# A change to a kernel

A Trainium2 kernel in Tile for eight cores. Each change is traced through the code before it is run; then its result is given, and at the end why.

## The inputs

From the reference program:

~~~python
D_MODEL = 2048
BATCH = 1
SEQ = 256
DEPTH = 2
D_CONV = D_MODEL // 2
CONV_WIDTH = 31
D_POOL = D_MODEL // 2
POOL_WINDOWS = (2, 4, 8, 16)
POOL_GROUP = D_POOL // len(POOL_WINDOWS)
D_SHORT = D_MODEL
SHORT_WIDTH = 3
D_FF = -(-8 * D_MODEL // (3 * 256)) * 256
N_EVEN = (DEPTH + 1) // 2
N_ODD = DEPTH // 2
EPS = 1e-6
kernel_name = 'hybrid_conformer_pool_shortconv_block'
_drawn_inputs = setup_float32
def setup_float32(seed: int = 0) -> dict:
    key = jax.random.key(0)
    ks = jax.random.split(key, 20)
    d = D_MODEL
    x = jax.random.normal(ks[0], (BATCH, SEQ, d), jnp.float32)
    mix_norm_e = 1.0 + 0.02 * jax.random.normal(ks[1], (N_EVEN, d), jnp.float32)
    w_in_e = _normal(ks[2], (N_EVEN, d, 2 * D_CONV + D_POOL), d)
    conv_w_e = _normal(ks[3], (N_EVEN, CONV_WIDTH, D_CONV), CONV_WIDTH)
    conv_b_e = 0.02 * jax.random.normal(ks[4], (N_EVEN, D_CONV), jnp.float32)
    ln_g_e = 1.0 + 0.02 * jax.random.normal(ks[5], (N_EVEN, D_CONV), jnp.float32)
    ln_b_e = 0.02 * jax.random.normal(ks[6], (N_EVEN, D_CONV), jnp.float32)
    w_pool_e = _normal(ks[7], (N_EVEN, len(POOL_WINDOWS), POOL_GROUP, POOL_GROUP), POOL_GROUP)
    pool_scale_e = 1.0 + 0.02 * jax.random.normal(ks[8], (N_EVEN, D_POOL), jnp.float32)
    w_out_e = _normal(ks[9], (N_EVEN, D_CONV + D_POOL, d), D_CONV + D_POOL)
    mix_norm_o = 1.0 + 0.02 * jax.random.normal(ks[10], (N_ODD, d), jnp.float32)
    w_in_o = _normal(ks[11], (N_ODD, d, 3 * D_SHORT), d)
    conv_w_o = _normal(ks[12], (N_ODD, SHORT_WIDTH, D_SHORT), SHORT_WIDTH)
    w_out_o = _normal(ks[13], (N_ODD, D_SHORT, d), D_SHORT)
    ffn_norm = 1.0 + 0.02 * jax.random.normal(ks[14], (DEPTH, d), jnp.float32)
    w_gate = _normal(ks[15], (DEPTH, d, D_FF), d)
    w_up = _normal(ks[16], (DEPTH, d, D_FF), d)
    w_down = _normal(ks[17], (DEPTH, D_FF, d), D_FF)
    final_norm = 1.0 + 0.02 * jax.random.normal(ks[18], (d,), jnp.float32)
    return {'x': x, 'mix_norm_e': mix_norm_e, 'w_in_e': w_in_e, 'conv_w_e': conv_w_e,
            'conv_b_e': conv_b_e, 'ln_g_e': ln_g_e, 'ln_b_e': ln_b_e, 'w_pool_e': w_pool_e,
            'pool_scale_e': pool_scale_e, 'w_out_e': w_out_e, 'mix_norm_o': mix_norm_o,
            'w_in_o': w_in_o, 'conv_w_o': conv_w_o, 'w_out_o': w_out_o, 'ffn_norm': ffn_norm,
            'w_gate': w_gate, 'w_up': w_up, 'w_down': w_down, 'final_norm': final_norm}
def setup_float32(seed=0):
    import zlib
    import numpy as np
    out = dict(_drawn_inputs(seed))
    spreads = {}
    factors = {'mix_norm_e': 2.921,
     'ln_g_e': 19.951,
     'ln_b_e': 21.259,
     'pool_scale_e': 4.055,
     'mix_norm_o': 2.696,
     'ffn_norm': 2.831,
     'final_norm': 8.082,
     'conv_b_e': 4.981}
    for name, (base, spread) in spreads.items():
        noise = np.random.default_rng([zlib.crc32(name.encode()), seed]).standard_normal(out[name].shape)
        drawn = base * np.exp(spread * noise) if base else spread * noise
        out[name] = __import__('jax').numpy.asarray(drawn.astype(out[name].dtype))
    for name, factor in factors.items():
        out[name] = (out[name] * factor).astype(out[name].dtype)
    return out
def setup_inputs():
    return {k: jnp.asarray(v).astype(jnp.bfloat16) for k, v in setup_float32(0).items()}
~~~

## The kernel

This version passes the check below.

~~~python
import numpy as np
import concourse.bass as bass
from concourse import mybir
BF = mybir.dt.bfloat16
F32 = mybir.dt.float32
ALU = mybir.AluOpType
ACT = mybir.ActivationFunctionType
S8 = ("core_a", "core_b", "hbm")
T = 128
EPS = 1e-6
IN_FLIGHT = 1 << 20
def input_shard_spec():
    return {
        "conv_w_e": (None, None, S8),
        "conv_b_e": (None, S8),
        "ln_g_e": (None, S8),
        "ln_b_e": (None, S8),
        "w_out_e": (None, None, S8),
        "mix_norm_o": (None, S8),
        "conv_w_o": (None, None, S8),
        "w_out_o": (None, None, S8),
        "ffn_norm": (None, S8),
        "w_gate": (None, None, S8),
        "w_up": (None, None, S8),
        "w_down": (None, None, S8),
        "final_norm": (S8,),
    }
def _bands():
    t = np.arange(256)
    out = np.zeros((8, 128, 2, 256), np.float32)
    for r in range(8):
        w = (2, 4, 8, 16)[r // 2]
        cnt = np.minimum(t + 1, w).astype(np.float32)
        src, dst = t[:, None], t[None, :]
        b = ((src <= dst) & (src > dst - w)) / cnt[None, :] - (src == dst)
        out[r] = b.reshape(2, 128, 256).transpose(1, 0, 2)
    return out
def kernel(tc, ins, outs):
    nc = tc.nc
    out = outs[0]
    import ml_dtypes
    bands = nc.inline_tensor(_bands().astype(ml_dtypes.bfloat16), name="pool_bands")
    ident_d = nc.inline_tensor(np.eye(128).astype(ml_dtypes.bfloat16), name="ident_bf")
    identf_d = nc.inline_tensor(np.eye(128).astype(np.float32), name="ident_f32")
    pid = nc.sync.partition_id()
    I32 = mybir.dt.int32
    def rsqrt(pool, y, x, shape):
        t = pool.tile(shape, F32, name=f"rsq{shape[1]}")
        nc.vector.tensor_scalar(y.bitcast(I32), x.bitcast(I32), -0.5, float(0x5F376908), op0=ALU.mult, op1=ALU.add)
        for c in (1.5008789, 1.5000006):
            nc.vector.scalar_tensor_tensor(t[:], y, -0.5, y, op0=ALU.mult, op1=ALU.mult)
            nc.vector.tensor_tensor(t[:], t[:], x, op=ALU.mult)
            nc.vector.scalar_tensor_tensor(y, t[:], c, y, op0=ALU.add, op1=ALU.mult)
    loads = []
    def wload(o, i):
        ins_ = nc.sync.dma_start(out=o, in_=i)
        size = 2 * int(np.prod(o.shape))
        ahead = size
        for prev, psize in reversed(loads):
            ahead += psize
            if ahead > IN_FLIGHT + psize:
                tc.add_manual_dep(
                    ins_.ins,
                    prev.ins.name,
                    mybir.DependencyInfo(mybir.DependencyClass.Sync, mybir.DependencyReason.DATA),
                    reason="pace weight loads",
                )
                break
        loads.append((ins_, size))
        return ins_
    with (
        tc.sbuf_pool(name="keep", bufs=1) as keep,
        tc.sbuf_pool(name="tmp", bufs=2) as tmp,
        tc.psum_pool(name="psA", bufs=4) as psA,
        tc.psum_pool(name="psB", bufs=2) as psB,
        tc.psum_pool(name="psC", bufs=2) as psC,
    ):
        ident = keep.tile([128, 128], BF, name="ident")
        identf = keep.tile([128, 128], F32, name="identf")
        ones = keep.tile([128, 128], BF, name="ones")
        ones8 = keep.tile([8, 128], F32, name="ones8")
        ones8s = keep.tile([8, 128], F32, name="ones8s")
        epst = keep.tile([128, 1], F32, name="epst")
        spinw = keep.tile([128, 128], BF, name="spinw")
        warm = keep.tile([128, 1], F32, name="warm")
        vec1 = keep.tile([128, 16], F32, name="vec1")
        vrow1 = keep.tile([16, 128], BF, name="vrow1")
        veca = keep.tile([128, 31], F32, name="veca")
        vrowa = keep.tile([31, 128], BF, name="vrowa")
        NV = 23
        vrow = keep.tile([NV, 128], BF, name="vrow")
        vec = keep.tile([128, NV], F32, name="vec")
        gfin = keep.tile([128, 256], BF, name="gfin")
        h = [keep.tile([128, 2, T], F32, name=f"h{s}") for s in range(2)]
        hg = [keep.tile([128, 2, T], F32, name=f"hg{s}") for s in range(2)]
        htok = [hg[s][:].rearrange("p j t -> p (j t)") for s in range(2)]
        statr = [keep.tile([8, 2 * T], F32, name=f"statr{s}") for s in range(2)]
        pr = [keep.tile([128, 8, T], BF, name=f"pr{s}") for s in range(2)]
        ar = [keep.tile([128, 8, T], BF, name=f"ar{s}") for s in range(2)]
        hr = [[keep.tile([128, 8, 2 * T], BF, name=f"hr0_{s}") for s in range(2)],
              [keep.tile([128, 8, 2 * T + 2], BF, name=f"hr1_{s}") for s in range(2)]]
        hr.append(hr[0])
        sr = [[keep.tile([8, T], F32, name=f"sr{l}_{s}") for s in range(2)] for l in range(3)]
        fsr = [keep.tile([128, 8, 2], F32, name=f"fsr{s}") for s in range(2)]
        g0r = [keep.tile([128, 8, 3 * T], BF, name=f"g0r{s}") for s in range(2)]
        g1r = [keep.tile([128, 8, 2 * T], BF, name=f"g1r{s}") for s in range(2)]
        ghr = [keep.tile([128, 4, T], BF, name=f"ghr{s}") for s in range(2)]
        yr = [[pr[s], ar[s]] for s in range(2)]
        fr = hr[1]
        shared = [*statr, *pr, *ar, *hr[0], *hr[1], *sr[0], *sr[1], *sr[2], *g0r, *g1r, *ghr, *fsr]
        gu0 = keep.tile([128, 16, 2, 384], BF, name="gu0")
        gu1 = keep.tile([128, 16, 2, 320], BF, name="gu1")
        wd = keep.tile([128, 8, 5, 256], BF, name="wd")
        wdh = keep.tile([128, 4, 256], BF, name="wdh")
        wo_e = keep.tile([128, 16, 256], BF, name="wo_e")
        sem_at = [0]
        NSEM = 40
        with tc.collective(
            replica_groups=[list(range(8))], shared_outs=[t[:] for t in shared], sems=NSEM
        ) as cc, tc.manual_schedule(engines={mybir.EngineType.PE, mybir.EngineType.Pool, mybir.EngineType.DVE, mybir.EngineType.Activation}):
            def bcast(dst, src, pattern, **kw):
                sem = cc.sems[sem_at[0]]
                sem_at[0] += 1
                inc = cc.remote_dma_broadcast_einops(dst, src, remote_sem=sem, repeat=pattern, **kw)
                cc.wait_inc(sem, inc, acquire=[dst])
            with tc.sbuf_pool(name="early", bufs=1) as early:
                xt = [early.tile([128, 2048], BF, name=f"xt{s}") for s in range(2)]
                xo = early.tile([128, 2, 256], BF, name="xo")
                xT = [early.tile([128, 16, T], BF, name=f"xT{s}") for s in range(2)]
                diag = early.tile([128, 31, 128], BF, name="diag")
                wv = early.tile([128, 16, 128], BF, name="wv")
                wg = early.tile([128, 16, 128], BF, name="wg")
                wb = early.tile([128, 16, 128], BF, name="wb")
                wp = early.tile([128, 4, 2, 256], BF, name="wp")
                band = early.tile([128, 2, 256], BF, name="band")
                aext = early.tile([128, 30 + 256], BF, name="aext")
                bt = [early.tile([128, 128], BF, name=f"bt{s}") for s in range(2)]
                p2 = [xT[s][:, 0:8, :] for s in range(2)]
                x2 = ins["x"][0]
                win = ins["w_in_e"][0]
                def winsec(base):
                    return win[:, bass.ds(pid * 128 + base, 128)].rearrange("(k p) c -> p k c", p=128)
                sc, gp = nc.scalar, nc.gpsimd
                for q in range(2):
                    wload(xt[0][:, 1024 * q:1024 * q + 1024], x2[0:128, 1024 * q:1024 * q + 1024])
                sc.dma_start(out=ident[:], in_=ident_d[:])
                sc.dma_start(out=vrow1[:], in_=ins["mix_norm_e"][0].rearrange("(a b) -> a b", b=128))
                sc.dma_start(out=vrowa[:], in_=ins["conv_w_e"][0])
                nc.vector.memset(spinw[:], 0.0)
                nc.vector.memset(epst[:], EPS)
                nc.vector.memset(warm[:], 0.0)
                sc.activation(warm[:], warm[:], ACT.Sigmoid)
                gp.dma_start(out=vrow[0:1, :], in_=ins["conv_b_e"][:])
                gp.dma_start(out=vrow[1:2, :], in_=ins["ln_g_e"][:])
                gp.dma_start(out=vrow[2:3, :], in_=ins["ln_b_e"][:])
                gp.dma_start(out=vrow[3:11, :], in_=ins["pool_scale_e"][0].rearrange("(a b) -> a b", b=128))
                gp.dma_start(out=vrow[11:15, :], in_=ins["ffn_norm"].rearrange("l (a b) -> (l a) b", b=128))
                gp.dma_start(out=vrow[15:17, :], in_=ins["mix_norm_o"][0].rearrange("(a b) -> a b", b=128))
                gp.dma_start(out=vrow[17:23, :], in_=ins["conv_w_o"][0].rearrange("k (a b) -> (k a) b", b=128))
                wload(wg[:], winsec(1024))
                wload(wv[:], winsec(0))
                wload(xt[1][:], x2[128:256, :])
                wload(wb[:], winsec(2048))
                wload(band[:], bands[bass.ds(pid, 1)].rearrange("o p s t -> (o p) s t"))
                wload(xo[:], x2[:, bass.ds(pid * 256, 256)].rearrange("(s p) c -> p s c", p=128))
                wload(wp[:], ins["w_pool_e"][0].rearrange("g (i p) c -> p g i c", p=128))
                woe = ins["w_out_e"][0].rearrange("(k p) c -> p k c", p=128)
                for k0 in (8, 12, 0, 4):
                    wload(wo_e[:, k0:k0 + 4, :], woe[:, k0:k0 + 4, :])
                def load_gu(l):
                    g_ = ins["w_gate"][l].rearrange("(k p) c -> p k c", p=128)
                    u_ = ins["w_up"][l].rearrange("(k p) c -> p k c", p=128)
                    for k0, k1 in ((0, 4), (4, 7), (7, 10), (10, 13), (13, 16)):
                        ks = slice(k0, k1)
                        wload(gu0[:, ks, 0, :], g_[:, ks, 0:384])
                        wload(gu0[:, ks, 1, :], u_[:, ks, 0:384])
                    for q in range(4):
                        ks = slice(4 * q, 4 * q + 4)
                        wload(gu1[:, ks, 0, :], g_[:, ks, 384:704])
                        wload(gu1[:, ks, 1, :], u_[:, ks, 384:704])
                def load_d(l):
                    d_ = ins["w_down"][l]
                    for r in range(8):
                        wload(wd[:, r, :, :], d_[704 * r:704 * r + 640, :].rearrange("(t p) c -> p t c", p=128))
                    dh = d_.rearrange("(r q) c -> r q c", q=704)[:, 640:704, :]
                    for a in range(4):
                        wload(wdh[:, a, :], dh[:, 16 * a:16 * a + 16, :])
                load_gu(0)
                load_d(0)
                nc.sync.dma_start(out=identf[:], in_=identf_d[:])
                nc.sync.dma_start(out=gfin[:], in_=ins["final_norm"][:].partition_broadcast(128))
                nc.gpsimd.memset(ones[:], 1.0)
                nc.gpsimd.memset(ones8[:], 1.0)
                nc.gpsimd.memset(ones8s[:], 1.0 / 1024)
                nc.gpsimd.memset(aext[:, 0:30], 0.0)
                wps = psC.tile([128, 128], F32, name="wps", tag="C")
                def spin(n):
                    for _ in range(n):
                        nc.tensor.matmul(wps[:], spinw[:], spinw[:], start=True, stop=True)
                spin(28)
                vps1 = psC.tile([128, 16], BF, name="vps1", tag="C")
                nc.tensor.transpose(vps1[:], vrow1[:], ident[0:16, 0:16])
                nc.scalar.copy(vec1[:], vps1[:])
                vpsa = psC.tile([128, 31], BF, name="vpsa", tag="C")
                nc.tensor.transpose(vpsa[:], vrowa[:], ident[0:31, 0:31])
                nc.scalar.copy(veca[:], vpsa[:])
                dg = [None, None]
                ssqs = [None, None]
                def xsq(s):
                    junk = xT[s][:].rearrange("p k t -> p (k t)")
                    ssq = ssqs[s] = tmp.tile([128, 2], F32, name="ssq")
                    nc.vector.scalar_tensor_tensor(junk[:, 0:1024], xt[s][:, 0:1024], 1.0, xt[s][:, 0:1024], op0=ALU.mult, op1=ALU.mult, accum_out=ssq[:, 0:1])
                    nc.scalar.activation(junk[:, 1024:2048], xt[s][:, 1024:2048], ACT.Square, accum_out=ssq[:, 1:2])
                def xrstd(s):
                    rst = tmp.tile([128, 1], F32, name="rst")
                    nc.vector.tensor_tensor(rst[:], ssqs[s][:, 0:1], ssqs[s][:, 1:2], op=ALU.add)
                    nc.vector.tensor_scalar(rst[:], rst[:], 1.0 / 2048, EPS, op0=ALU.mult, op1=ALU.add)
                    rsq = tmp.tile([128, 1], F32, name="rsq")
                    rsqrt(tmp, rsq[:], rst[:], [128, 1])
                    dg[s] = tmp.tile([128, 128], BF, name="dg")
                    nc.vector.tensor_scalar(dg[s][:], ident[:], rsq[:, 0:1], None, op0=ALU.mult)
                def xtrans(s):
                    for k4 in range(4):
                        px = psA.tile([128, 4, T], F32, name="px", tag="A")
                        for i in range(4):
                            k = 4 * k4 + i
                            nc.tensor.matmul(px[:, i, :], xt[s][:, 128 * k:128 * k + 128], dg[s][:], start=True, stop=True)
                        if k4 % 2 == 0:
                            g4 = vec1[:, 4 * k4:4 * k4 + 4].unsqueeze(2).to_broadcast([128, 4, T])
                            nc.vector.tensor_tensor(xT[s][:, 4 * k4:4 * k4 + 4, :], px[:], g4, op=ALU.mult)
                        else:
                            for i in range(4):
                                k = 4 * k4 + i
                                nc.scalar.mul(xT[s][:, k, :], px[:, i, :], vec1[:, k:k + 1])
                def diags(ks, eng):
                    for k in ks:
                        if eng is nc.scalar:
                            eng.mul(diag[:, k, :], ident[:], veca[:, k:k + 1])
                        else:
                            eng.tensor_scalar(diag[:, k, :], ident[:], veca[:, k:k + 1], None, op0=ALU.mult)
                def xown(s):
                    pxo = psC.tile([128, 2, T], BF, name="pxo", tag="C")
                    for j in range(2):
                        nc.tensor.transpose(pxo[:, j, :], xo[:, s, 128 * j:128 * j + 128], ident[:])
                    nc.scalar.copy(h[s][:], pxo[:])
                    for j in range(2):
                        nc.vector.tensor_scalar(hg[s][:, j, :], h[s][:, j, :], gv[:, j:j + 1], None, op0=ALU.mult)
                def gate(s):
                    pg = psB.tile([128, T], F32, name="pg", tag="B")
                    for k in range(16):
                        nc.tensor.matmul(pg[:], wg[:, k, :], xT[s][:, k, :], start=k == 0, stop=k == 15)
                    sg = tmp.tile([128, T], F32, name="sg")
                    nc.scalar.activation(sg[:], pg[:], ACT.Sigmoid)
                    return sg
                def val(s):
                    pv = psB.tile([128, T], F32, name="pv", tag="B")
                    for k in range(16):
                        nc.tensor.matmul(pv[:], wv[:, k, :], xT[s][:, k, :], start=k == 0, stop=k == 15)
                    return pv
                def glu(s, pv, sg):
                    nc.vector.tensor_tensor(aext[:, 30 + T * s:30 + T * s + T], pv[:], sg[:], op=ALU.mult)
                ac = [early.tile([128, T], F32, name=f"ac{s}") for s in range(2)]
                st = [early.tile([128, 2 * T], BF, name=f"st{s}") for s in range(2)]
                lnv = [{} for s in range(2)]
                def conv(s):
                    pc = psC.tile([128, T], F32, name="pc", tag="C")
                    for k in range(31):
                        nc.tensor.matmul(pc[:], diag[:, k, :], aext[:, T * s + k:T * s + k + T], start=k == 0, stop=k == 30)
                    nc.scalar.activation(st[s][:, T:2 * T], pc[:], ACT.Square, bias=vec[:, 0:1])
                    nc.scalar.activation(st[s][:, 0:T], pc[:], ACT.Identity, bias=vec[:, 0:1])
                    nc.vector.tensor_scalar(ac[s][:], pc[:], vec[:, 0:1], None, op0=ALU.add)
                def stats(s):
                    pst = psC.tile([128, 2 * T], F32, name="pst", tag="C")
                    nc.tensor.matmul(pst[:], ones[:], st[s][:], start=True, stop=True)
                    srow = tmp.tile([1, 2 * T], F32, name="srow")
                    nc.scalar.copy(srow[:], pst[0:1, :])
                    bcast(statr[s][:], srow[:], "R p f -> S (R p) f")
                def b_proj(s):
                    pb = psB.tile([128, 128], F32, name="pb", tag="B")
                    for k in range(16):
                        nc.tensor.matmul(pb[:], xT[s][:, k, :], wb[:, k, :], start=k == 0, stop=k == 15)
                    nc.scalar.copy(bt[s][:], pb[:])
                def pool(s):
                    pp = psC.tile([128, T], F32, name="pp", tag="C")
                    for s2 in range(s + 1):
                        nc.tensor.matmul(pp[:], bt[s2][:], band[:, s2, T * s:T * s + T], start=s2 == 0, stop=s2 == s)
                    po = tmp.tile([128, T], BF, name="po")
                    nc.scalar.copy(po[:], pp[:])
                    bcast(pr[s][:], po[:], "R p f -> S p R f")
                def ln_a(s):
                    ps = psC.tile([128, 2 * T], F32, name="pls", tag="C")
                    nc.tensor.matmul(ps[:], ones8s[:], statr[s][:], start=True, stop=True)
                    m2 = tmp.tile([128, T], F32, name="m2")
                    mu = tmp.tile([128, T], F32, name="mu")
                    nc.vector.tensor_copy(mu[:], ps[:, 0:T])
                    nc.vector.tensor_tensor(m2[:], mu[:], mu[:], op=ALU.mult)
                    xc = tmp.tile([128, T], F32, name="xc")
                    nc.vector.tensor_tensor(xc[:], ac[s][:], mu[:], op=ALU.subtract)
                    va = tmp.tile([128, T], F32, name="va")
                    nc.vector.tensor_tensor(va[:], ps[:, T:2 * T], m2[:], op=ALU.subtract)
                    nc.vector.tensor_scalar(va[:], va[:], 0.0, EPS, op0=ALU.max, op1=ALU.add)
                    sd = tmp.tile([128, T], F32, name="sd")
                    rsqrt(tmp, sd[:], va[:], [128, T])
                    return xc, sd
                def ln_b(s, xc, sd):
                    nc.vector.tensor_tensor(xc[:], xc[:], sd[:], op=ALU.mult)
                    sg = tmp.tile([128, T], F32, name="sg2")
                    nc.scalar.activation(sg[:], xc[:], ACT.Sigmoid, scale=vec[:, 1:2], bias=vec[:, 2:3])
                    nc.vector.tensor_scalar(xc[:], xc[:], vec[:, 1:2], vec[:, 2:3], op0=ALU.mult, op1=ALU.add)
                    ao = tmp.tile([128, T], BF, name="ao")
                    nc.vector.tensor_tensor(ao[:], xc[:], sg[:], op=ALU.mult)
                    bcast(ar[s][:], ao[:], "R p f -> S p R f")
                def pool2(s):
                    for gp_ in range(2):
                        pq = psB.tile([128, 4, T], F32, name="pq", tag="B")
                        for gi in range(2):
                            g = 2 * gp_ + gi
                            for m in range(2):
                                for i in range(2):
                                    nc.tensor.matmul(pq[:, 2 * gi + m, :], wp[:, g, i, 128 * m:128 * m + 128], pr[s][:, 2 * g + i, :], start=i == 0, stop=i == 1)
                        for q in range(4):
                            c = 4 * gp_ + q
                            nc.scalar.mul(p2[s][:, c, :], pq[:, q, :], vec[:, 3 + c:4 + c])
                spin(28)
                xsq(0)
                xrstd(0)
                diags(range(0, 31, 3), nc.gpsimd)
                diags(range(1, 31, 3), nc.scalar)
                xtrans(0)
                diags(range(2, 31, 3), nc.vector)
                sg0 = gate(0)
                pv0 = val(0)
                glu(0, pv0, sg0)
                vps = psC.tile([128, NV], BF, name="vps", tag="C")
                nc.tensor.transpose(vps[:], vrow[:], ident[0:NV, 0:NV])
                nc.vector.tensor_copy(vec[:], vps[:])
                sq2048 = float(np.sqrt(2048.0))
                gv = keep.tile([128, 6], F32, name="gv")
                nc.vector.tensor_scalar(gv[:], vec[:, 11:17], sq2048, None, op0=ALU.mult)
                xsq(1)
                xrstd(1)
                conv(0)
                stats(0)
                b_proj(0)
                pool(0)
                xtrans(1)
                ln0 = ln_a(0)
                sg1 = gate(1)
                pv1 = val(1)
                glu(1, pv1, sg1)
                ln_b(0, *ln0)
                pool2(0)
                conv(1)
                xown(0)
                xown(1)
                GC = (0, 4, 2)
                def resid(s, po, l):
                    hb = tmp.tile([128, 2, T], BF, name="hb")
                    for j in range(2):
                        nc.vector.scalar_tensor_tensor(hb[:, j, :], po[:, j, :], gv[:, GC[l] + j:GC[l] + j + 1], hg[s][:, j, :], op0=ALU.mult, op1=ALU.add)
                    bcast(hr[l][s][:, :, 0:2 * T], hb[:].rearrange("p j t -> p (j t)"), "R p f -> S p R f")
                    nc.vector.tensor_tensor(h[s][:], h[s][:], po[:], op=ALU.add)
                    hq = tmp.tile([128, 2, T], BF, name="hq", tag="hq")
                    nc.scalar.activation(hq[:], h[s][:], ACT.Square)
                    def send():
                        pss = psC.tile([128, T], F32, name="pss", tag="C")
                        for j in range(2):
                            nc.tensor.matmul(pss[:], ones[:], hq[:, j, :], start=j == 0, stop=j == 1)
                        srow = tmp.tile([1, T], F32, name="srow2")
                        nc.scalar.copy(srow[:], pss[0:1, :])
                        bcast(sr[l][s][:], srow[:], "R p f -> S (R p) f")
                        if l < 2:
                            for j in range(2):
                                nc.vector.tensor_scalar(hg[s][:, j, :], h[s][:, j, :], gv[:, GC[l + 1] + j:GC[l + 1] + j + 1], None, op0=ALU.mult)
                    return send
                def rnorm(l, s):
                    pr_ = psC.tile([128, T], F32, name="prn", tag="C")
                    nc.tensor.matmul(pr_[:], ones8[:], sr[l][s][:], start=True, stop=True)
                    R = tmp.tile([128, T], F32, name="R")
                    vs = tmp.tile([128, T], F32, name="vs")
                    nc.vector.tensor_scalar(vs[:], pr_[:], 2048 * EPS, None, op0=ALU.add)
                    rsqrt(tmp, R[:], vs[:], [128, T])
                    return R
                pos = [psA.tile([128, 2, T], F32, name=f"poe{s}", tag="A") for s in range(2)]
                def wout_e(s, part):
                    for j in range(2):
                        for k in range(8):
                            if part == 0:
                                nc.tensor.matmul(pos[s][:, j, :], wo_e[:, 8 + k, 128 * j:128 * j + 128], p2[s][:, k, :], start=k == 0 and j == 0, stop=False)
                            else:
                                nc.tensor.matmul(pos[s][:, j, :], wo_e[:, k, 128 * j:128 * j + 128], ar[s][:, k, :], start=False, stop=k == 7 and j == 1)
                wout_e(0, 0)
                stats(1)
                wout_e(0, 1)
                snd0 = resid(0, pos[0], 0)
                b_proj(1)
                pool(1)
                snd0()
                ln1 = ln_a(1)
                ln_b(1, *ln1)
                pool2(1)
                wout_e(1, 0)
                wout_e(1, 1)
                snd1 = resid(1, pos[1], 0)
            with tc.sbuf_pool(name="late", bufs=1, reuse_waits="tile") as late:
                wi = late.tile([128, 16, 3, 256], BF, name="wi")
                wo_o = late.tile([128, 16, 256], BF, name="wo_o")
                win_o = ins["w_in_o"][0]
                for sec in (1, 2, 0):
                    v_ = win_o[:, bass.ds(pid * 256 + 2048 * sec, 256)].rearrange("(k p) c -> p k c", p=128)
                    for q in range(4):
                        ks = slice(4 * q, 4 * q + 4)
                        wload(wi[:, ks, sec, :], v_[:, ks, :])
                woo = ins["w_out_o"][0].rearrange("(k p) c -> p k c", p=128)
                for q in range(4):
                    wload(wo_o[:, 4 * q:4 * q + 4, :], woo[:, 4 * q:4 * q + 4, :])
                def hk(l, s, k):
                    return hr[l][s][:, k // 2, T * (k % 2):T * (k % 2) + T]
                def bc3(R, n):
                    return R[:].unsqueeze(1).to_broadcast([128, n, T])
                def gu_group0(l, s, mid):
                    pg = psA.tile([128, 3, T], F32, name="pg0", tag="A")
                    pu = psA.tile([128, 3, T], F32, name="pu0", tag="A")
                    for q, (k0, k1) in enumerate(((0, 4), (4, 7), (7, 10), (10, 13), (13, 16))):
                        for i, ps in enumerate((pg, pu)):
                            for m in range(3):
                                for k in range(k0, k1):
                                    nc.tensor.matmul(ps[:, m, :], gu0[:, k, i, 128 * m:128 * m + 128], hk(l, s, k), start=k == 0 and m == 0, stop=k == 15 and m == 2)
                        if q < 3 and mid[q] is not None:
                            mid[q]()
                    R = Rs[s]
                    gr = tmp.tile([128, 3, T], BF, name="gr")
                    nc.vector.tensor_tensor(gr[:], pg[:], bc3(R, 3), op=ALU.mult)
                    nc.scalar.activation(gr[:], gr[:], ACT.Silu)
                    ur = tmp.tile([128, 3, T], BF, name="ur")
                    nc.vector.tensor_tensor(ur[:], pu[:], bc3(R, 3), op=ALU.mult)
                    nc.vector.tensor_tensor(ur[:], ur[:], gr[:], op=ALU.mult)
                    bcast(g0r[s][:], ur[:].rearrange("p m t -> p (m t)"), "R p f -> S p R f")
                def gu_group1(l, s, R):
                    pg = psA.tile([128, 3, T], F32, name="pg1", tag="A")
                    pu = psA.tile([128, 2, T], F32, name="pu1", tag="A")
                    for m in range(2):
                        for k in range(16):
                            nc.tensor.matmul(pg[:, m, :], gu1[:, k, 0, 128 * m:128 * m + 128], hk(l, s, k), start=k == 0, stop=k == 15)
                    for k in range(16):
                        for i in range(2):
                            nc.tensor.matmul(pg[64 * i:64 * i + 64, 2, :], gu1[:, k, i, 256:320], hk(l, s, k), start=k == 0, stop=k == 15)
                    for m in range(2):
                        for k in range(16):
                            nc.tensor.matmul(pu[:, m, :], gu1[:, k, 1, 128 * m:128 * m + 128], hk(l, s, k), start=k == 0, stop=k == 15)
                    gr = tmp.tile([128, 2, T], BF, name="gr1")
                    gh = tmp.tile([64, T], BF, name="gh")
                    uh = tmp.tile([64, T], BF, name="uh")
                    nc.vector.tensor_tensor(gh[:], pg[0:64, 2, :], R[0:64, :], op=ALU.mult)
                    nc.scalar.activation(gh[:], gh[:], ACT.Silu)
                    nc.vector.tensor_tensor(uh[:], pg[64:128, 2, :], R[64:128, :], op=ALU.mult)
                    nc.vector.tensor_tensor(uh[:], uh[:], gh[:], op=ALU.mult)
                    bcast(ghr[s][:], uh[:], "R (a b) f -> S (R b) a f", sizes={"a": 4, "b": 16})
                    nc.vector.tensor_tensor(gr[:], pg[:, 0:2, :], bc3(R, 2), op=ALU.mult)
                    nc.scalar.activation(gr[:], gr[:], ACT.Silu)
                    ur = tmp.tile([128, 2, T], BF, name="ur1")
                    nc.vector.tensor_tensor(ur[:], pu[:], bc3(R, 2), op=ALU.mult)
                    nc.vector.tensor_tensor(ur[:], ur[:], gr[:], op=ALU.mult)
                    bcast(g1r[s][:], ur[:].rearrange("p m t -> p (m t)"), "R p f -> S p R f")
                def ktiles(s):
                    ks = [(wd[:, r, t, :], g0r[s][:, r, T * t:T * t + T]) for r in range(8) for t in range(3)]
                    ks += [(wdh[:, a, :], ghr[s][:, a, :]) for a in range(4)]
                    ks += [(wd[:, r, 3 + t, :], g1r[s][:, r, T * t:T * t + T]) for r in range(8) for t in range(2)]
                    return ks
                Rs = [None, None]
                def ffn_up(l, snd):
                    def mkR(s):
                        def f():
                            Rs[s] = rnorm(l, s)
                        return f
                    gu_group0(l, 0, (snd, mkR(0), None))
                    gu_group0(l, 1, (mkR(1), None, None))
                    for s in range(2):
                        gu_group1(l, s, Rs[s])
                ffn_up(0, snd1)
                load_gu(1)
                snd = None
                for s in range(2):
                    po = psB.tile([128, 2, T], F32, name="pod", tag="B")
                    ks = ktiles(s)
                    for j in range(2):
                        for i, (w_, a_) in enumerate(ks):
                            nc.tensor.matmul(po[:, j, :], w_[:, 128 * j:128 * j + 128], a_, start=i == 0, stop=i == len(ks) - 1)
                        if j == 0 and snd is not None:
                            snd()
                    snd = resid(s, po, 1)
                load_d(1)
                cv = late.tile([128, 2, 2 + 256], F32, name="cv")
                nc.vector.memset(cv[:, :, 0:2], 0.0)
                for s in range(2):
                    pcc = psA.tile([128, 2, T], F32, name="pcc", tag="A")
                    pvv = psA.tile([128, 2, T], F32, name="pvv", tag="A")
                    pbb = psA.tile([128, 2, T], F32, name="pbb", tag="A")
                    for sec, ps in ((1, pcc), (2, pvv), (0, pbb)):
                        for j in range(2):
                            for k in range(16):
                                nc.tensor.matmul(ps[:, j, :], wi[:, k, sec, 128 * j:128 * j + 128], hk(1, s, k), start=k == 0, stop=k == 15)
                            if sec == 1 and j == 0:
                                if s == 0:
                                    snd()
                                R = rnorm(1, s)
                    R2 = tmp.tile([128, T], F32, name="R2")
                    nc.vector.tensor_tensor(R2[:], R[:], R[:], op=ALU.mult)
                    cr = tmp.tile([128, 2, T], F32, name="cr", tag="cr")
                    nc.vector.tensor_tensor(cr[:], pcc[:], bc3(R2, 2), op=ALU.mult)
                    o0 = 2 + T * s
                    nc.vector.tensor_tensor(cv[:, :, o0:o0 + T], pvv[:], cr[:], op=ALU.mult)
                    cy = tmp.tile([128, 2, T], F32, name="cy")
                    for j in range(2):
                        nc.vector.tensor_scalar(cy[:, j, :], cv[:, j, o0 - 2:o0 - 2 + T], vec[:, 17 + j:18 + j], None, op0=ALU.mult)
                    for tap in (1, 2):
                        for j in range(2):
                            w_ = vec[:, 17 + 2 * tap + j:18 + 2 * tap + j]
                            nc.vector.scalar_tensor_tensor(cy[:, j, :], cv[:, j, o0 - 2 + tap:o0 - 2 + tap + T], w_, cy[:, j, :], op0=ALU.mult, op1=ALU.add)
                    nc.vector.tensor_tensor(cy[:], cy[:], bc3(R, 2), op=ALU.mult)
                    yb = tmp.tile([128, 2, T], BF, name="yb")
                    for j in range(2):
                        nc.vector.tensor_tensor(yb[:, j, :], pbb[:, j, :], cy[:, j, :], op=ALU.mult)
                        bcast(yr[s][j][:], yb[:, j, :], "R p f -> S p R f")
                snd = None
                for s in range(2):
                    po = psB.tile([128, 2, T], F32, name="poo", tag="B")
                    for j in range(2):
                        for k in range(16):
                            nc.tensor.matmul(po[:, j, :], wo_o[:, k, 128 * j:128 * j + 128], yr[s][k % 2][:, k // 2, :], start=k == 0, stop=k == 15)
                        if j == 0 and snd is not None:
                            snd()
                    snd = resid(s, po, 2)
                ffn_up(2, snd)
                for s in range(2):
                    pt = psC.tile([128, 256], F32, name="pt", tag="C")
                    for j in range(2):
                        nc.tensor.transpose(pt[:, 128 * j:128 * j + 128], h[s][:, j, :], identf[:])
                    nc.scalar.copy(htok[s], pt[:])
                nc.scalar.activation(warm[:], warm[:], ACT.Sqrt)
                def finish(s, engs):
                    tot = tmp.tile([128, 1], F32, name="tot")
                    nc.vector.reduce_sum(tot[:], fsr[s][:], axis=mybir.AxisListType.XY)
                    nc.scalar.activation(tot[:], tot[:], ACT.Sqrt, scale=1.0 / 2048, bias=epst[:, 0:1])
                    tr = tmp.tile([128, 1], F32, name="tr")
                    nc.vector.reciprocal(tr[:], tot[:])
                    for q in range(4):
                        rs = slice(2 * q, 2 * q + 2)
                        nc.vector.tensor_scalar(fr[s][:, rs, 0:256], fr[s][:, rs, 0:256], tr[:, 0:1], None, op0=ALU.mult)
                        engs[q % len(engs)].dma_start(
                            out=out[0, T * s:T * s + T, 512 * q:512 * q + 512].rearrange("p (r c) -> p r c", c=256),
                            in_=fr[s][:, rs, 0:256],
                        )
                for s in range(2):
                    ks = ktiles(s)
                    fs = tmp.tile([128, 2], F32, name="fs")
                    for c, cs in enumerate((slice(0, 128), slice(128, 256))):
                        w = cs.stop - cs.start
                        pf = psB.tile([128, w], F32, name="pf", tag="B")
                        for i, (w_, a_) in enumerate(ks):
                            nc.tensor.matmul(pf[:], a_, w_[:, cs], start=i == 0, stop=i == len(ks) - 1)
                        fin = tmp.tile([128, w], F32, name="fin", tag="cr")
                        nc.vector.tensor_tensor(fin[:], pf[:], htok[s][:, cs], op=ALU.add)
                        pay = tmp.tile([128, w], BF, name="pay")
                        nc.vector.tensor_tensor(pay[:], fin[:], gfin[:, cs], op=ALU.mult)
                        bcast(fr[s][:, :, cs], pay[:], "R p f -> S p R f")
                        fq = tmp.tile([128, w], BF, name="fq", tag="hq")
                        nc.scalar.activation(fq[:], fin[:], ACT.Square, accum_out=fs[:, c:c + 1])
                        if s == 1 and c == 0:
                            finish(0, [nc.sync])
                    bcast(fsr[s][:], fs[:], "R p f -> S p R f")
                finish(1, [nc.sync, nc.scalar])
~~~

## The check

Each version is built for the chip and then run in the instruction-level simulator with its race detector on. The run must end, and the outputs must be finite and agree with the reference within bounds. A version can fail by a data race, a semaphore race, a deadlock, NaN or inf, wrong values, a read of memory that it has not written, or a refusal by the build. The simulator fills memory that was never written with NaN and refuses most reads of bytes that still belong to an earlier tile. Tile gives a tile its slot at its first write; tiles of one tag take their slots in the order in which the code first writes them, while other ready work may be reordered; a deadlock over slots is found when the kernel is built.

## Change 1, to the kernel above

~~~diff
--- before.py
+++ after.py
@@ -8,7 +8,6 @@
 S8 = ("core_a", "core_b", "hbm")
 T = 128
 EPS = 1e-6
-IN_FLIGHT = 1 << 20
 def input_shard_spec():
     return {
         "conv_w_e": (None, None, S8),
@@ -52,13 +51,14 @@
             nc.vector.tensor_tensor(t[:], t[:], x, op=ALU.mult)
             nc.vector.scalar_tensor_tensor(y, t[:], c, y, op0=ALU.add, op1=ALU.mult)
     loads = []
+    window = [1 << 20]
     def wload(o, i):
         ins_ = nc.sync.dma_start(out=o, in_=i)
         size = 2 * int(np.prod(o.shape))
         ahead = size
         for prev, psize in reversed(loads):
             ahead += psize
-            if ahead > IN_FLIGHT + psize:
+            if ahead > window[0] + psize:
                 tc.add_manual_dep(
                     ins_.ins,
                     prev.ins.name,
@@ -163,7 +163,10 @@
                 wload(wb[:], winsec(2048))
                 wload(band[:], bands[bass.ds(pid, 1)].rearrange("o p s t -> (o p) s t"))
                 wload(xo[:], x2[:, bass.ds(pid * 256, 256)].rearrange("(s p) c -> p s c", p=128))
-                wload(wp[:], ins["w_pool_e"][0].rearrange("g (i p) c -> p g i c", p=128))
+                wpv = ins["w_pool_e"][0].rearrange("g (i p) c -> p g i c", p=128)
+                for g0 in range(0, 4, 2):
+                    wload(wp[:, g0:g0 + 2], wpv[:, g0:g0 + 2])
+                window[0] = 704 << 10
                 woe = ins["w_out_e"][0].rearrange("(k p) c -> p k c", p=128)
                 for k0 in (8, 12, 0, 4):
                     wload(wo_e[:, k0:k0 + 4, :], woe[:, k0:k0 + 4, :])
@@ -187,6 +190,7 @@
                         wload(wdh[:, a, :], dh[:, 16 * a:16 * a + 16, :])
                 load_gu(0)
                 load_d(0)
+                window[0] = 1 << 20
                 nc.sync.dma_start(out=identf[:], in_=identf_d[:])
                 nc.sync.dma_start(out=gfin[:], in_=ins["final_norm"][:].partition_broadcast(128))
                 nc.gpsimd.memset(ones[:], 1.0)
@@ -198,12 +202,6 @@
                     for _ in range(n):
                         nc.tensor.matmul(wps[:], spinw[:], spinw[:], start=True, stop=True)
                 spin(28)
-                vps1 = psC.tile([128, 16], BF, name="vps1", tag="C")
-                nc.tensor.transpose(vps1[:], vrow1[:], ident[0:16, 0:16])
-                nc.scalar.copy(vec1[:], vps1[:])
-                vpsa = psC.tile([128, 31], BF, name="vpsa", tag="C")
-                nc.tensor.transpose(vpsa[:], vrowa[:], ident[0:31, 0:31])
-                nc.scalar.copy(veca[:], vpsa[:])
                 dg = [None, None]
                 ssqs = [None, None]
                 def xsq(s):
@@ -219,13 +217,13 @@
                     rsqrt(tmp, rsq[:], rst[:], [128, 1])
                     dg[s] = tmp.tile([128, 128], BF, name="dg")
                     nc.vector.tensor_scalar(dg[s][:], ident[:], rsq[:, 0:1], None, op0=ALU.mult)
-                def xtrans(s):
+                def xtrans(s, on_dve):
                     for k4 in range(4):
                         px = psA.tile([128, 4, T], F32, name="px", tag="A")
                         for i in range(4):
                             k = 4 * k4 + i
                             nc.tensor.matmul(px[:, i, :], xt[s][:, 128 * k:128 * k + 128], dg[s][:], start=True, stop=True)
-                        if k4 % 2 == 0:
+                        if k4 in on_dve:
                             g4 = vec1[:, 4 * k4:4 * k4 + 4].unsqueeze(2).to_broadcast([128, 4, T])
                             nc.vector.tensor_tensor(xT[s][:, 4 * k4:4 * k4 + 4, :], px[:], g4, op=ALU.mult)
                         else:
@@ -238,13 +236,17 @@
                             eng.mul(diag[:, k, :], ident[:], veca[:, k:k + 1])
                         else:
                             eng.tensor_scalar(diag[:, k, :], ident[:], veca[:, k:k + 1], None, op0=ALU.mult)
-                def xown(s):
-                    pxo = psC.tile([128, 2, T], BF, name="pxo", tag="C")
-                    for j in range(2):
-                        nc.tensor.transpose(pxo[:, j, :], xo[:, s, 128 * j:128 * j + 128], ident[:])
-                    nc.scalar.copy(h[s][:], pxo[:])
-                    for j in range(2):
-                        nc.vector.tensor_scalar(hg[s][:, j, :], h[s][:, j, :], gv[:, j:j + 1], None, op0=ALU.mult)
+                def xown():
+                    pxo = psC.tile([128, 2, 2, T], BF, name="pxo", tag="C")
+                    for s in range(2):
+                        for j in range(2):
+                            nc.tensor.transpose(pxo[:, s, j, :], xo[:, s, 128 * j:128 * j + 128], ident[:])
+                    for s in range(2):
+                        nc.scalar.copy(h[s][:], pxo[:, s])
+                def xgain():
+                    for s in range(2):
+                        for j in range(2):
+                            nc.vector.tensor_scalar(hg[s][:, j, :], h[s][:, j, :], gv[:, j:j + 1], None, op0=ALU.mult)
                 def gate(s):
                     pg = psB.tile([128, T], F32, name="pg", tag="B")
                     for k in range(16):
@@ -266,12 +268,13 @@
                     pc = psC.tile([128, T], F32, name="pc", tag="C")
                     for k in range(31):
                         nc.tensor.matmul(pc[:], diag[:, k, :], aext[:, T * s + k:T * s + k + T], start=k == 0, stop=k == 30)
+                    nc.scalar.activation(st[s][:, 0:T], pc[:], ACT.Identity, bias=vec[:, 0:1])
                     nc.scalar.activation(st[s][:, T:2 * T], pc[:], ACT.Square, bias=vec[:, 0:1])
-                    nc.scalar.activation(st[s][:, 0:T], pc[:], ACT.Identity, bias=vec[:, 0:1])
                     nc.vector.tensor_scalar(ac[s][:], pc[:], vec[:, 0:1], None, op0=ALU.add)
                 def stats(s):
                     pst = psC.tile([128, 2 * T], F32, name="pst", tag="C")
-                    nc.tensor.matmul(pst[:], ones[:], st[s][:], start=True, stop=True)
+                    for i in range(2):
+                        nc.tensor.matmul(pst[:, T * i:T * i + T], ones[:], st[s][:, T * i:T * i + T], start=True, stop=True)
                     srow = tmp.tile([1, 2 * T], F32, name="srow")
                     nc.scalar.copy(srow[:], pst[0:1, :])
                     bcast(statr[s][:], srow[:], "R p f -> S (R p) f")
@@ -291,11 +294,9 @@
                     ps = psC.tile([128, 2 * T], F32, name="pls", tag="C")
                     nc.tensor.matmul(ps[:], ones8s[:], statr[s][:], start=True, stop=True)
                     m2 = tmp.tile([128, T], F32, name="m2")
-                    mu = tmp.tile([128, T], F32, name="mu")
-                    nc.vector.tensor_copy(mu[:], ps[:, 0:T])
-                    nc.vector.tensor_tensor(m2[:], mu[:], mu[:], op=ALU.mult)
+                    nc.scalar.activation(m2[:], ps[:, 0:T], ACT.Square)
                     xc = tmp.tile([128, T], F32, name="xc")
-                    nc.vector.tensor_tensor(xc[:], ac[s][:], mu[:], op=ALU.subtract)
+                    nc.vector.tensor_tensor(xc[:], ac[s][:], ps[:, 0:T], op=ALU.subtract)
                     va = tmp.tile([128, T], F32, name="va")
                     nc.vector.tensor_tensor(va[:], ps[:, T:2 * T], m2[:], op=ALU.subtract)
                     nc.vector.tensor_scalar(va[:], va[:], 0.0, EPS, op0=ALU.max, op1=ALU.add)
@@ -321,13 +322,20 @@
                         for q in range(4):
                             c = 4 * gp_ + q
                             nc.scalar.mul(p2[s][:, c, :], pq[:, q, :], vec[:, 3 + c:4 + c])
+                xsq(0)
+                vps1 = psC.tile([128, 16], BF, name="vps1", tag="C")
+                nc.tensor.transpose(vps1[:], vrow1[:], ident[0:16, 0:16])
+                nc.scalar.copy(vec1[:], vps1[:])
+                vpsa = psC.tile([128, 31], BF, name="vpsa", tag="C")
+                nc.tensor.transpose(vpsa[:], vrowa[:], ident[0:31, 0:31])
+                nc.scalar.copy(veca[:], vpsa[:])
                 spin(28)
-                xsq(0)
                 xrstd(0)
                 diags(range(0, 31, 3), nc.gpsimd)
                 diags(range(1, 31, 3), nc.scalar)
-                xtrans(0)
-                diags(range(2, 31, 3), nc.vector)
+                xtrans(0, (0, 2, 3))
+                diags((2, 11, 20, 29), nc.scalar)
+                diags((5, 8, 14, 17, 23, 26), nc.vector)
                 sg0 = gate(0)
                 pv0 = val(0)
                 glu(0, pv0, sg0)
@@ -343,7 +351,8 @@
                 stats(0)
                 b_proj(0)
                 pool(0)
-                xtrans(1)
+                xtrans(1, (0, 2))
+                xown()
                 ln0 = ln_a(0)
                 sg1 = gate(1)
                 pv1 = val(1)
@@ -351,8 +360,7 @@
                 ln_b(0, *ln0)
                 pool2(0)
                 conv(1)
-                xown(0)
-                xown(1)
+                xgain()
                 GC = (0, 4, 2)
                 def resid(s, po, l):
                     hb = tmp.tile([128, 2, T], BF, name="hb")
@@ -381,39 +389,6 @@
                     nc.vector.tensor_scalar(vs[:], pr_[:], 2048 * EPS, None, op0=ALU.add)
                     rsqrt(tmp, R[:], vs[:], [128, T])
                     return R
-                pos = [psA.tile([128, 2, T], F32, name=f"poe{s}", tag="A") for s in range(2)]
-                def wout_e(s, part):
-                    for j in range(2):
-                        for k in range(8):
-                            if part == 0:
-                                nc.tensor.matmul(pos[s][:, j, :], wo_e[:, 8 + k, 128 * j:128 * j + 128], p2[s][:, k, :], start=k == 0 and j == 0, stop=False)
-                            else:
-                                nc.tensor.matmul(pos[s][:, j, :], wo_e[:, k, 128 * j:128 * j + 128], ar[s][:, k, :], start=False, stop=k == 7 and j == 1)
-                wout_e(0, 0)
-                stats(1)
-                wout_e(0, 1)
-                snd0 = resid(0, pos[0], 0)
-                b_proj(1)
-                pool(1)
-                snd0()
-                ln1 = ln_a(1)
-                ln_b(1, *ln1)
-                pool2(1)
-                wout_e(1, 0)
-                wout_e(1, 1)
-                snd1 = resid(1, pos[1], 0)
-            with tc.sbuf_pool(name="late", bufs=1, reuse_waits="tile") as late:
-                wi = late.tile([128, 16, 3, 256], BF, name="wi")
-                wo_o = late.tile([128, 16, 256], BF, name="wo_o")
-                win_o = ins["w_in_o"][0]
-                for sec in (1, 2, 0):
-                    v_ = win_o[:, bass.ds(pid * 256 + 2048 * sec, 256)].rearrange("(k p) c -> p k c", p=128)
-                    for q in range(4):
-                        ks = slice(4 * q, 4 * q + 4)
-                        wload(wi[:, ks, sec, :], v_[:, ks, :])
-                woo = ins["w_out_o"][0].rearrange("(k p) c -> p k c", p=128)
-                for q in range(4):
-                    wload(wo_o[:, 4 * q:4 * q + 4, :], woo[:, 4 * q:4 * q + 4, :])
                 def hk(l, s, k):
                     return hr[l][s][:, k // 2, T * (k % 2):T * (k % 2) + T]
                 def bc3(R, n):
@@ -468,16 +443,53 @@
                     ks += [(wd[:, r, 3 + t, :], g1r[s][:, r, T * t:T * t + T]) for r in range(8) for t in range(2)]
                     return ks
                 Rs = [None, None]
+                def mkR(l, s):
+                    def f():
+                        Rs[s] = rnorm(l, s)
+                    return f
                 def ffn_up(l, snd):
-                    def mkR(s):
-                        def f():
-                            Rs[s] = rnorm(l, s)
-                        return f
-                    gu_group0(l, 0, (snd, mkR(0), None))
-                    gu_group0(l, 1, (mkR(1), None, None))
+                    gu_group0(l, 0, (snd, mkR(l, 0), None))
+                    gu_group0(l, 1, (mkR(l, 1), None, None))
                     for s in range(2):
                         gu_group1(l, s, Rs[s])
-                ffn_up(0, snd1)
+                pos = [psA.tile([128, 2, T], F32, name=f"poe{s}", tag="A") for s in range(2)]
+                def wout_e(s, part):
+                    for j in range(2):
+                        for k in range(8):
+                            if part == 0:
+                                nc.tensor.matmul(pos[s][:, j, :], wo_e[:, 8 + k, 128 * j:128 * j + 128], p2[s][:, k, :], start=k == 0 and j == 0, stop=False)
+                            else:
+                                nc.tensor.matmul(pos[s][:, j, :], wo_e[:, k, 128 * j:128 * j + 128], ar[s][:, k, :], start=False, stop=k == 7 and j == 1)
+                wout_e(0, 0)
+                stats(1)
+                wout_e(0, 1)
+                snd0 = resid(0, pos[0], 0)
+                b_proj(1)
+                pool(1)
+                snd0()
+                ln1 = ln_a(1)
+                ln_b(1, *ln1)
+                def rest1():
+                    pool2(1)
+                    wout_e(1, 0)
+                gu_group0(0, 0, (None, mkR(0, 0), rest1))
+                wout_e(1, 1)
+                snd1 = resid(1, pos[1], 0)
+            with tc.sbuf_pool(name="late", bufs=1, reuse_waits="tile") as late:
+                wi = late.tile([128, 16, 3, 256], BF, name="wi")
+                wo_o = late.tile([128, 16, 256], BF, name="wo_o")
+                win_o = ins["w_in_o"][0]
+                for sec in (1, 2, 0):
+                    v_ = win_o[:, bass.ds(pid * 256 + 2048 * sec, 256)].rearrange("(k p) c -> p k c", p=128)
+                    for q in range(4):
+                        ks = slice(4 * q, 4 * q + 4)
+                        wload(wi[:, ks, sec, :], v_[:, ks, :])
+                woo = ins["w_out_o"][0].rearrange("(k p) c -> p k c", p=128)
+                for q in range(4):
+                    wload(wo_o[:, 4 * q:4 * q + 4, :], woo[:, 4 * q:4 * q + 4, :])
+                gu_group0(0, 1, (snd1, mkR(0, 1), None))
+                for s in range(2):
+                    gu_group1(0, s, Rs[s])
                 load_gu(1)
                 snd = None
                 for s in range(2):
~~~

### Trace

1. Hunks in order.
 - `IN_FLIGHT` becomes `window[0]`: 1 MiB, then 704 KiB, then 1 MiB. It touches only the pacing edges of `wload`.
 - `wp` is loaded in two halves.
 - The `vps1`/`vpsa` transposes (tag C) move after `xsq(0)`.
 - `xtrans` takes `on_dve`.
 - `xown` uses one `pxo` tile `[128,2,2,T]`. `xgain` is split off.
 - `conv` swaps two activations. `stats` makes two matmuls.
 - `ln_a` drops `mu`; ACT squares PSUM, and DVE reads PSUM.
 - `diags` for k=2,5,... is split between ACT and DVE.
 - `hk`, `bc3`, the `gu_group` functions, `ktiles`, `mkR` and `ffn_up` move into the `early` block.
 - `gu_group0(0, 0, ...)` runs before `wout_e(1, 1)`, with `rest1` inside it. Tags A, B, C and the semaphore numbering are affected.

2. Can the pacing make a cycle? The edge always goes from the new load to an earlier `prev`. First `wo_e` piece: 256 KiB. After the two `wp` halves `ahead` is 768 KiB (limit 704+256); with `xo` (128 KiB) it is 896 > 832, so it waits for `xo`. The largest load under 704 KiB is a `gu0` piece at 384 KiB. Only backward edges arise. The data waits of readers come from the tiles, not from pacing.

3. `wp[:, g0:g0 + 2]` and `wpv[:, g0:g0 + 2]` are both `[128,2,2,256]`. g0=0 and 2 cover all four groups that `pool2` reads.

4. Tag C has two slots. Write order: `wps`, `vps1`, `vpsa`, then `spin(28)` on `wps` again. `wps` keeps one slot, and `vpsa` needs the slot of `vps1`, freed by `nc.scalar.copy(vec1[:], vps1[:])`. On ACT that copy now follows the Square of `xsq(0)`, which needs only `xt[0]`. No PE work feeds that Square, so PE waits and is released. `veca` is written before the first `diags`, and `vec1` before `xtrans(0, ...)`.

5. Are all 31 diagonals written? `range(2,31,3)` is 2,5,8,11,14,17,20,23,26,29. ACT takes 2,11,20,29 and DVE 5,8,14,17,23,26. All ten are there. In `xtrans(0, (0,2,3))` DVE covers k 0-3 and 8-15, ACT k 4-7; `xtrans(1, (0,2))` is as before.

6. `pxo` is 2·2·128·2 B = 1024 B, inside one bank. Each unit-step, even-length transpose lands at its own address, and by the Trainium skill's PSUM page the later ones clear bits, not data. `pxo[:, s]` is `[128,2,T]`, like `h[s]`. `xo` is loaded earlier. `xgain()` writes `hg` before the first `resid`, and `gv` exists by then.

7. `stats`: two `start=True` matmuls go to columns 0:128 and 128:256 of one bank. Neither half is accumulated into again, so clearing the other's bits loses nothing. The first half reads only the Identity half of `st`, now written first.

8. `ln_a`: ACT reads `ps[:, 0:T]` while DVE subtracts from the same bank. Could that be a bank collision? The skill's PSUM page says even two reads by different engines collide. Tile, however, serializes any same-bank pair of two engines within a tensor, and these are accesses of one tile `ps`. Each DVE instruction has a single PSUM input: `ac` with `ps`, then `ps` with `m2`. The mean and variance are unchanged in value. `mu` has no remaining reader.

9. ACT now waits for `statr[0]` in `ln_a(0)` ahead of the sigmoid of `gate(1)`. Does any core's sending of `statr[0]` need that later ACT work? `srow` and `po` are copied before it, so no cross-core cycle forms. The same holds for `statr[1]`: its `srow` copy precedes `resid(0)`.

10. Tag A, four slots. After the `px` tiles the first writes are `poe0`, then `pg0` and `pu0` of `gu_group0(0, 0)`, then `poe1` inside `rest1`. That is four tiles, so `poe1` gets a slot even if `poe0` is still held. The `tile()` call for `poe1` comes early, but the slot comes at the write. For `gu_group0(0, 1)`, `pg0` can take the slot of `poe0`, freed by `resid(0, ...)`; `pu0` needs one of the first pair, freed by the `gr`/`ur` multiplies. Those need `Rs[0]` and PE work already issued ahead. PE never stands before its own release.

11. Accumulation across the interleaving: `wout_e(1, 0)` opens `poe1` with start at k=0, j=0; the j=1 columns find bits cleared and overwrite. Between it and `wout_e(1, 1)` PE writes pieces q=3,4 to `pg` and `pu`, which are other banks. `pg`/`pu` are likewise open while `pool2(1)` writes `pq` (tag B), and `prn` is in tag C. No `start` lands in an open group's bank.

12. Reads before writes in `gu_group0(0, 0, (None, mkR(0, 0), rest1))`:
 - `hk(0, 0, k)` reads `hr[0][0]`, sent in `resid(0, pos[0], 0)`.
 - At q=1 `rnorm(0, 0)` reads `sr[0][0]`, sent by `snd0()`, called before `ln_a(1)`.
 - At q=2 `pool2(1)` reads `pr[1]`, sent by `pool(1)`.
 - `R = Rs[s]` is taken after the loop, when `mkR` has filled it.
 - `wout_e(1, 1)` reads `ar[1]`, sent by `ln_b(1, *ln1)` earlier.
 - `gu0` is loaded by `load_gu(0)`.
 Every sender stands earlier in program order on every core, so engine order gives no cycle between cores.

13. `p2[1]` overwrites `xT[1][:, 0:8]`; the readers `gate`, `val` and `b_proj(1)` come first. The `late` pool opens after `wout_e(1, 1)`, with its reuse of early memory tracked per tile.

14. Tmp slots: `R` holds `Rs[0]` and `Rs[1]`, two buffers, and the next `R` comes after both `gu_group1` calls. `hq` of `resid(0)` is consumed in `snd0()`, and that of `resid(1)` in `snd1` at `mid[0]`. Neither blocks.

15. Semaphores: 6 (stats, pool, ln) + 12 (`resid`) + 4 (`gu_group0`) + 8 (`gu_group1`) + 4 (`yb`) + 6 (final) = 40 = `NSEM`. Each broadcast has its own index, and all cores trace one order. `g0r[0]` has no earlier reader that its first remote write could disturb. Reuse of `pr[1]` as `yr[1][0]` still comes after all cores' `hr` broadcasts, which follow `pool2(1)`.

16. Names: `mkR(l, s)` is used with l=0 and, in `ffn_up(2, snd)`, with l=2; `snd1` survives the block. Space shrinks by the two `mu` slots.

17. Weighing: nothing found leads to a failure. The riskiest new access is the shared read of `ps` by ACT and DVE, closed by Tile's same-bank serialization; next is `poe1` as fourth tag-A tile, closed by `psA` with `bufs=4`. The forecast is that the version passes.

Verdict before the run: it passes the check (chance of passing: 88 in 100).

### Result

The version passed the check.

## Why change 1 passed

A near version was refused by the build:

~~~text
AssertionError: tensor_tensor: in0 and in1 cannot both be in PSUM; an instruction reads at most one non-scalar input from PSUM (copy one to SBUF first)
~~~

From that version to this one:

~~~diff
--- before.py
+++ after.py
@@ -295,5 +295,5 @@
                     nc.tensor.matmul(ps[:], ones8s[:], statr[s][:], start=True, stop=True)
                     m2 = tmp.tile([128, T], F32, name="m2")
-                    nc.vector.tensor_tensor(m2[:], ps[:, 0:T], ps[:, 0:T], op=ALU.mult)
+                    nc.scalar.activation(m2[:], ps[:, 0:T], ACT.Square)
                     xc = tmp.tile([128, T], F32, name="xc")
                     nc.vector.tensor_tensor(xc[:], ac[s][:], ps[:, 0:T], op=ALU.subtract)
~~~

The easiest place to break is `ln_a`. Removing `mu` sends its two uses straight to PSUM: the square of the mean, and the subtraction from `ac`. A VectorE instruction may take at most one tensor input from PSUM.

The near version formed `m2` with `nc.vector.tensor_tensor(m2[:], ps[:, 0:T], ps[:, 0:T], op=ALU.mult)`. Both inputs lie in `ps`, although they are the same bytes, and the build refused it: "in0 and in1 cannot both be in PSUM". This version writes `nc.scalar.activation(m2[:], ps[:, 0:T], ACT.Square)`, one PSUM input on ScalarE, with the result in SBUF.

The other readers keep the rule: `ac[s][:]` is in SBUF beside `ps[:, 0:T]`, and `m2[:]` is in SBUF beside `ps[:, T:2 * T]`. The rule comes from the message and also from the Trainium skill's PSUM page, which says the chip reads a second PSUM input as zeros without an error. That chip behaviour is not run here.

Because ScalarE and VectorE now both read the bank of `ps`, a collision was the next risk. Tile orders two engines' accesses to one bank within a tensor. The interleaved `gu_group0` holds too: `poe0`, `pg0`, `pu0` and `poe1` fill exactly the four slots of `psA`.

The trace in hindsight. The forecast was right. Step 8 decided it: it counts one PSUM input for each VectorE instruction of `ln_a` that reads `ps` and settles the shared bank of `ps` by Tile's ordering. Step 10 covers the other real risk, four tag-A tiles in four slots.

Recounted: `wo_e` pacing 256+256+256+128 = 896 against 704+128 = 832 KiB; ten diagonals from `range(2,31,3)`; semaphores 6+12+4+8+4+6 = 40.

Step 15 is loose in one clause: the `hr` broadcast of `resid(0, pos[0], 0)` comes before `pool2(1)`, but those from `resid(1, pos[1], 0)` on follow it, and they are enough to order the reuse of `pr[1]`.

The pass settles the doubts on slot deadlock, cross-core waits in step 9 and open accumulation groups in step 11, as far as the check goes. No step rested on omitted lines; the collision freedom on a chip is not run.

To carry over. When a change drops an SBUF copy of a matmul result and reads PSUM directly, count the PSUM tensor inputs of every VectorE instruction that used the copy, including a square that names the same slice twice. Then check what orders a second engine's accesses to that bank.
